# Hybrid layer: dilated attention, state-space branch, MLP, for prompt and samples

A Trainium2 kernel in Tile, and a series of changes to it. Each change is traced through the code, then its result is given.

Dense projections run as jobs on the tensor engine: weights are split into two float32r parts, three matmul groups accumulate into one of three `mm` PSUM tiles, and an `evac` writes the result to SBUF. Around them, Python generators in `sides` (attention units, biases, modulation, decode, state-space chunks) are advanced by `pump` once `clock` moves on; a side that yields `'wait'` passes the turn to the next. PE instructions keep the order in which the code issues them, since `tc.manual_schedule` names that engine, while other engines' ready work may be reordered. Each attention unit takes its Q, K and V from three `big` tiles in `qk[u % 2]` and pipelines `scores`, `tok`, `turn` and `values` over eight blocks through small pools of `st`, `o`, `kv`, `pt` and `ps` slots. Dependencies follow the order in which accesses are traced, and slots pass on when the last access of the earlier tile is done.

## The inputs

The reference program's inputs, by name, type and shape:

~~~text
x_prompt: float32 [1, 1024, 1024]
x_sample: float32 [8, 1, 1024]
cache_kv_g0: float32 [1, 8, 128, 2, 4, 64]
cache_kv_g1: float32 [1, 8, 512, 2, 4, 64]
cache_kv_g2: float32 [1, 8, 2048, 2, 4, 64]
state_ssm: float32 [1, 8, 32, 64, 128]
state_conv: float32 [1, 8, 3, 4096]
c_prompt: float32 [1, 1024]
c_sample: float32 [8, 1024]
rel_bias: float32 [32, 12]
w_ada: float32 [1, 1024, 6144]
b_ada: float32 [1, 6144]
norm1_g: float32 [1, 1024]
norm2_g: float32 [1, 1024]
w_in: float32 [1, 1024, 10528]
conv_w: float32 [1, 4, 4096]
conv_b: float32 [1, 4096]
dt_bias: float32 [1, 32]
a_log: float32 [1, 32]
d_skip: float32 [1, 32]
ssd_norm_g: float32 [1, 2048]
w_o_attn: float32 [1, 256, 1024]
w_o_ssd: float32 [1, 2048, 1024]
w_out: float32 [1, 1024, 1024]
w_up: float32 [1, 1024, 4096]
w_down: float32 [1, 4096, 1024]
final_g: float32 [1024]
~~~

## The kernel

This version passes the check below. Parts that the changes do not touch are left out, as marked.

~~~python
import math
from contextlib import ExitStack
import concourse.bass as bass
import concourse.tile as tile
from concourse import mybir
F32 = mybir.dt.float32
F32R = mybir.dt.float32r
I32 = mybir.dt.int32
AF = mybir.ActivationFunctionType
OP = mybir.AluOpType
AX = mybir.AxisListType
PSUM = bass.MemoryType.PSUM
DRAM = bass.MemoryType.DRAM
D = 1024
S = 1024
NB = 8
NT = S + NB
CH = [(0, 384), (384, 384), (768, 264)]
GROUPS = [(128, 1), (512, 4), (2048, 16)]
EPS = 1e-6
CKB = (19, 10)
Q_C, K_C, V_C, Z_C, X_C, B_C, C_C, DT_C, GA_C, GS_C = (
    0, 768, 1536, 2304, 4352, 6400, 7424, 8448, 8480, 9504)
R_BADA, R_N1, R_N2, R_CB, R_SG = 0, 48, 56, 64, 96
def dap(src, offset, ap):
    return bass.AP(tensor=src.tensor, offset=src.offset + offset, ap=ap)
def trunk(tc, I, O):
    nc = tc.nc
    ctx = ExitStack()
    with ctx:
        _trunk(ctx, tc, nc, I, O)
def _trunk(ctx, tc, nc, I, O):
    V, A, P, T = nc.vector, nc.scalar, nc.gpsimd, nc.tensor
    dma = nc.sync.dma_start
    ctx.enter_context(tc.manual_schedule(engines={mybir.EngineType.PE}))
    consts = ctx.enter_context(tc.tile_pool(name="consts", bufs=1))
    dram = ctx.enter_context(tc.tile_pool(name="dram", bufs=1, space=DRAM))
    psum = ctx.enter_context(tc.tile_pool(name="psum", bufs=1, space=PSUM))
    wp = ctx.enter_context(tc.tile_pool(name="wp", bufs=1))
    hp_ = ctx.enter_context(tc.tile_pool(name="hp", bufs=1))
    def ps_mm():
        return psum.tile([128, 512], F32, name="mm", tag="mm", bufs=3)
    def ps_():
        return psum.tile([128, 512], F32, name="ps", tag="ps", bufs=5)
    def h_tiles(halo=0):
        return tuple([[hp_.tile([128, nt + (halo if ci else 0)], F32R, name=p, tag=f"{p}{ci}", bufs=8)
                       for ci, (_, nt) in enumerate(CH)] for _ in range(8)] for p in ('hh', 'hl'))
    def chs(t):
        return [t[:, t0:t0 + nt] for t0, nt in CH]
# ... lines 50 to 54 left out
    def load_raw(src, r0, kt, c0, n, pool=None, bufs=None):
        if not pool:
            raws.append(raws.pop(0))
            pool, bufs = raws[-1]
        raw = pool.tile([128, 512], F32, name="wraw", tag="wraw", bufs=bufs)
        raw = raw[:, :kt * n].rearrange("p (a b) -> p a b", a=kt)
        cols = src.shape[1]
        lastw[0] = dma(raw, dap(src, r0 * cols + c0, [[cols, 128], [128 * cols, kt], [1, n]]))
        return raw
    def load_w(src, r0, kt, c0, n, side=False, into=None, raw=None):
# ... lines 65 to 68 left out
        elif side:
            hi = wp.tile([128, 256], F32R, name="shi", tag="shi", bufs=2)
            lo = wp.tile([128, 256], F32R, name="slo", tag="slo", bufs=2)
        else:
            hi = wp.tile([128, 512], F32R, name="whi", tag="whi", bufs=4)
            lo = wp.tile([128, 512], F32R, name="wlo", tag="wlo", bufs=4)
        hi, lo = (x[:, :kt * n].rearrange("p (a b) -> p a b", a=kt) for x in (hi, lo))
        A.copy(hi, raw)
        P.tensor_tensor(lo, raw, hi, op=OP.subtract)
        return hi, lo
    class Dense:
        def __init__(self, src, r0, c0, n, x, evac, pre=None, halo=0):
            self.a = (src, r0, c0, n, x, evac, pre)
            self.halo = halo
            self.units = self.raw = None
        def fetch(self, kt=4):
            if self.raw is None:
                src, r0, c0, n, x, *_ = self.a
                nk = self.nk = len(x[0]) if isinstance(x, tuple) else 8
                self.kt = kt
                self.raw = [load_raw(src, r0 + 128 * k, min(kt, nk - k), c0, n) for k in range(0, nk, kt)]
# ... lines 90 to 99 left out
        def steps(self):
            src, r0, c0, n, x, evac, pre = self.a
            if pre:
                pre()
            xh, xl = x if isinstance(x, tuple) else x()
            nk = len(xh)
            for ci, (t0, nt) in enumerate(CH):
                idle = 0
                while gated[0] and live[ci // 2] >= CKB[ci // 2] - 1 and idle < 20:
                    clock[0] += 1
                    idle = 0 if pump(2) else idle + 1
                ps = ps_mm()
                m = nt + (self.halo if ci else 0)
                for k in range(nk):
                    wh, wl = self.units[k]
                    a, b = xh[k][ci], xl[k][ci]
                    T.matmul(ps[:n, :m], wh, a, start=(k == 0), stop=False)
                    T.matmul(ps[:n, :m], wh, b, start=False, stop=False)
                    T.matmul(ps[:n, :m], wl, a, start=False, stop=(k == nk - 1))
                evac(ci, t0, nt, ps)
                yield
    sides = []
    live = [0, 0]
    gated = [0]
    clock = [0]
    def rest(n):
        t = clock[0] + n
        while clock[0] < t:
            yield 'wait'
    def pump(n):
        done = 0
        while n > 0:
            for g in list(sides):
                r = next(g, 'end')
                if r == 'end':
                    sides.remove(g)
                if r != 'wait':
                    break
            else:
                return done
            n -= 1
            done += 1
        return done
    def drain():
        while sides:
            clock[0] += 1
            pump(2)
    nxt = []
    def run(jobs, pace=0.0, after=None, ahead=1):
        credit = 0.0
        jobs = list(jobs)
        for i, job in enumerate(jobs):
            job.load()
            if i + 1 < len(jobs):
                jobs[i + 1].load()
            elif after is not None:
                after.load()
            for j in jobs[i + 2:i + 1 + ahead]:
                j.fetch()
            for _ in job.steps():
                clock[0] += 1
                credit += pace
                k = int(credit)
                credit -= k
                pump(k)
    cst = consts.tile([128, 257], F32, name="cst")
    dma(cst, I['c_masks'])
    ident, tri, ones = cst[:, :128], cst[:, 128:256], cst[:, 256:]
    vecT = consts.tile([128, 112], F32, name="vecT")
    cwT = consts.tile([128, 4, 32], F32, name="cwT")
    mod = consts.tile([128, 48, 9], F32, name="mod")
    cT = consts.tile([128, 8, 9], F32, name="cT")
    A1 = consts.tile([128, 8, 9], F32, name="A1")
    dtk = consts.tile([128, 9, 32], F32, name="dtk")
    acs = consts.tile([128, 8, 32], F32, name="acs")
    dcy = consts.tile([128, 8, 32], F32, name="dcy")
    cdk = consts.tile([128, 8, 32], F32, name="cdk")
    dsel = consts.tile([128, 16, 17], F32, name="dsel")
    att_d = dram.tile([3, 2, NT, 132], F32, name="att_d")
    xT_d = dram.tile([8, 128, NT], F32, name="xT_d")
    rep_d = dram.tile([12, 128, 384], F32, name="rep_d")
    qkv_d = dram.tile([3, 8, 768], F32, name="qkv_d")
    bc_d = dram.tile([8, 2, 8, 128], F32, name="bc_d")
    ac_d = dram.tile([2, 32, 1024], F32, name="ac_d")
    HALO = 4
# ... lines 185 to 187 left out
    def rsqrt_cols(y, v, t):
        V.tensor_scalar(y.bitcast(I32), v.bitcast(I32), -0.5, 1597463007.0, op0=OP.mult, op1=OP.add)
        for _ in range(3):
            V.tensor_tensor(t, v, y, op=OP.mult)
            V.scalar_tensor_tensor(t, t, -0.5, y, op0=OP.mult, op1=OP.mult)
            V.scalar_tensor_tensor(y, t, 1.5, y, op0=OP.add, op1=OP.mult)
    class Mod:
        def __init__(self, q, pool, bufs):
            self.q, self.pool, self.bufs = q, pool, bufs
            self.r = {}
        def raw(self, k):
            if k < 8:
                r = self.r[k] = self.pool.tile([128, 2048], F32, name="wada", tag="wada", bufs=self.bufs)
                lastw[0] = dma(r, dap(w_ada, 128 * k * 6 * D + 2048 * self.q, [[6 * D, 128], [1, 2048]]))
        def steps(self, slow=False):
            m = self.pool.tile([128, 512], F32, name="m4", tag="m4", bufs=1)
            P.memset(m, 0.0)
            for k in range(self.bufs):
                self.raw(k)
            if slow:
                yield from rest(2)
            ps = ps_() if slow else ps_mm()
            for k in range(8):
                for j in range(4):
                    T.matmul(ps[32 * j:32 * j + 9, :], cT[:, k, :], self.r[k][:, 512 * j:512 * (j + 1)],
                             start=(k == 0), stop=(k == 7))
                self.raw(k + self.bufs)
                yield from rest(2 if slow else 0)
            for j in range(4):
                sl = slice(32 * j, 32 * j + 9)
                (A.copy if j % 2 else V.tensor_copy)(m[sl], ps[sl])
            if slow:
                yield from rest(1)
            pt = ps_()
            for i in range(4):
                T.transpose(pt[:, i * 128:(i + 1) * 128], m[:, i * 128:(i + 1) * 128], ident)
            f0 = 16 * self.q
            V.tensor_tensor(mod[:, f0:f0 + 16, :].rearrange("p (j i) c -> p j i c", i=4),
                            pt.rearrange("p (i j c) -> p j i c", i=4, j=4)[:, :, :, :9],
                            vecT[:, R_BADA + f0:R_BADA + f0 + 16].rearrange("p (j i) -> p j i", i=4)[:, :, :, None]
                            .to_broadcast([128, 4, 4, 9]), op=OP.add)
            yield
    def rstd_cols(sq, scale, eps, pool):
        ps = ps_()
        for i in range(3):
            T.matmul(ps[:, i:i + 1], sq[:, i * 128:(i + 1) * 128], ones, start=True, stop=True)
        r = pool.tile([128, 3, 3], F32, name="rstd", tag="rstd", bufs=2)
        V.tensor_scalar(r[:, 1], ps[:, :3], scale, eps, op0=OP.mult, op1=OP.add)
        rsqrt_cols(r[:, 0], r[:, 1], r[:, 2])
        return r[:, 0]
    qk_cm = [tc.tile_pool(name="qka", bufs=1), tc.tile_pool(name="qkb", bufs=1, side="right")]
    qk = [qk_cm[0].__enter__(), None]
    dr_cm = tc.tile_pool(name="dr", bufs=1)
    dr = dr_cm.__enter__()
    dtraw = dr.tile([32, NT], F32, name="dtraw")
    def dt_evac(ci, t0, nt, ps):
        V.tensor_copy(dtraw[:, t0:t0 + nt], ps[:32, :nt])
    dj = Dense(w_in, 0, DT_C, 32, h_, dt_evac)
    p0_cm = tc.tile_pool(name="p0", bufs=1)
    p0 = p0_cm.__enter__()
    px_cm = tc.tile_pool(name="px", bufs=1)
    px = px_cm.__enter__()
    def xt_tile():
        return px.tile([128, 1024], F32, name="xt", tag="xt", bufs=5)
    c9 = xt_tile()[:9]
    dma(c9[0:1], I['c_prompt'])
    dma(c9[1:9], I['c_sample'])
    xt = []
    def load_x(ci):
        for j in range(3 * ci, 3 * ci + 3):
            x = xt_tile()
            if j < 8:
                dma(x, I['x_prompt'][0, j * 128:(j + 1) * 128, :])
            else:
                dma(x[:8], I['x_sample'].rearrange("b o d -> (b o) d"))
            xt.append(x)
    mod0 = Mod(0, p0, 3).steps()
    v1 = px.tile([112, 128], F32, name="v1")
# ... lines 266 to 270 left out
    v2 = px.tile([128, 128], F32, name="v2")
    dma(v2, I['conv_w'].rearrange("o k (a b) -> (o k a) b", b=128))
    ss = p0.tile([128, 9], F32, name="ss")
    V.memset(ss, 1.0)
    rs = p0.tile([128, 2, 9], F32, name="rs")
# ... lines 276 to 290 left out
    def make_x(ci):
        js = range(3 * ci, 3 * ci + 3)
        t0, nt = CH[ci]
        for j in js:
            n = 128 if j < 8 else 8
            junk = px.tile([128, 1024], mybir.dt.bfloat16, name="junk", tag="junk", bufs=1)
            A.activation(junk[:n], xt[j][:n], AF.Square, accum_out=ss[:n, j:j + 1])
        c3 = slice(3 * ci, 3 * ci + 3)
        V.tensor_scalar(ss[:, c3], ss[:, c3], 1.0 / D, EPS, op0=OP.mult, op1=OP.add)
        rsqrt_cols(rs[:, 0, c3], ss[:, c3], rs[:, 1, c3])
        st = {}
        for k in range(8):
            if k % 2 == 0:
                st[k] = st[k + 1] = px.tile([128, 2, 384], F32, name="xT", tag="xT", bufs=3)
            ps = ps_()
            for i, j in enumerate(js):
                n = 128 if j < 8 else 8
                T.transpose(ps[:, i * 128:i * 128 + n], xt[j][:n, k * 128:(k + 1) * 128], ident[:n, :n])
            A.copy(st[k][:, k % 2, :nt], ps[:, :nt])
            if k == 0:
                rb = ps_()
                for i, j in enumerate(js):
                    T.transpose(rb[:, i * 128:(i + 1) * 128], rs[:, 0, j:j + 1].to_broadcast([128, 128]), ident)
            x = xn[k, ci] = p0.tile([128, nt], F32, name="xn", tag=f"xn{ci}", bufs=8)
# ... lines 315 to 317 left out
    def make_h(ci):
        t0, nt = CH[ci]
        n = min(S, t0 + nt) - t0
        for k in range(8):
            x = xn[k, ci]
            V.tensor_scalar(x[:, :n], x[:, :n], A1[:, k, 0:1], mod[:, k, 0:1], op0=OP.mult, op1=OP.add)
            if nt > n:
                V.tensor_tensor(x[:, n:nt], x[:, n:nt], A1[:, k, 1:9], op=OP.mult)
                V.tensor_tensor(x[:, n:nt], x[:, n:nt], mod[:, k, 1:9], op=OP.add)
            A.copy(h_[0][k][ci], x)
            V.tensor_tensor(h_[1][k][ci], x, h_[0][k][ci], op=OP.subtract)
            if ci:
                for y, z in zip(hx_, h_):
                    A.copy(y[k][ci][:, :HALO], z[k][ci - 1][:, CH[ci - 1][1] - HALO:])
    make_x(0)
    for _ in mod0:
# ... lines 334 to 338 left out
    def ck(n=384, count=0, dt=F32):
        k = int(n <= 264)
        live[k] += count
        return ckp.tile([128, (384, 264)[k]], dt, name="ck", tag=f"ck{k}", bufs=CKB[k])
    def abig():
        return at.tile([128, NT], F32, name="big", tag="big", bufs=12)
    def bias_side():
        relb = dp.tile([33, 12], F32, name="relb")
# ... lines 347 to 349 left out
        for g in range(3):
            ohs.append(dp.tile([33, 384], F32, name="oh", tag="oh", bufs=2))
            dma(ohs[g], I['c_onehot'][:, g, :])
        yield from rest(2)
        for g in range(3):
            oh = ohs[g]
            for h in range(4 * g, 4 * g + 4):
                ps = ps_()
                T.matmul(ps[:, :384], relb[:, h:h + 1].to_broadcast([33, 128]), oh, start=True, stop=True)
                st = dp.tile([128, 384], F32, name="rep", tag="oh2", bufs=2)
                V.tensor_copy(st, ps[:, :384])
                dma(rep_d[h], st)
                repped.add(h)
                if h % 2:
                    yield from rest(1)
    def attn_jobs(u, tiles):
        g, t = divmod(u, 2)
        dil = GROUPS[g][1]
        jobs = []
        for w, c in enumerate((Q_C, K_C, V_C)):
            def pre():
                while u > 1 and ats[u - 2] in sides:
                    clock[0] += 1
                    pump(2)
                tiles.append(qk[u % 2].tile([128, NT], F32, name="big", tag="big", bufs=3))
            def evac(ci, t0, nt, ps, w=w):
                dst = tiles[w]
                n = min(S, t0 + nt) - t0
                i0 = t0 // dil
                o = dst[:, :S].rearrange("p (r i) -> p i r", r=dil)[:, i0:i0 + n // dil, :]
                i = ps[:, :n].rearrange("p (i r) -> p i r", r=dil)
                if w == 0:
                    A.mul(o, i, 0.125)
                elif w == 1:
                    A.copy(o, i)
                else:
                    V.tensor_copy(o, i)
                if nt > n:
                    if w == 0:
                        V.tensor_scalar(dst[:, S:], ps[:, n:nt], 0.125, None, op0=OP.mult)
                    else:
                        V.tensor_copy(dst[:, S:], ps[:, n:nt])
                    if w == 2:
                        tiles.append('made')
            jobs.append(Dense(w_in, 0, c + g * 256 + t * 128, 128, h_, evac, pre=pre))
        return jobs
    def attn_side(u, tiles):
        g, t = divmod(u, 2)
        while len(tiles) < 4 or 4 * g + 2 * t + 1 not in repped or (u and scored[u - 1] < 8):
            yield 'wait'
        win, dil = GROUPS[g]
        off = min(win, 2048)
        qt, kt, vt = tiles[:3]
        ko = O[f'kv_g{g}_prompt']
        bias = at.tile([128, 2, 256], F32, name="bias", tag="bias", bufs=2)
        h0 = 4 * g + 2 * t
# ... lines 406 to 417 left out
        def tok(j):
            kout = j == 7 if g == 0 else (j % 2 == 1 if g == 1 else True)
            kv = vtok[j] = at.tile([128, 2, 128], F32, name="kv", tag="kv", bufs=5)
            ps = ps_()
            T.transpose(ps[:, 128:256], vt[:, j * 128:(j + 1) * 128], ident)
            if not kout:
                A.copy(kv[:, 1, :], ps[:, 128:256])
                return
            T.transpose(ps[:, 0:128], kt[:, j * 128:(j + 1) * 128], ident)
            A.copy(kv.rearrange("p k c -> p (k c)"), ps[:, :256])
            if g == 0:
                dma(dap(ko, t * 128, [[512, 128], [256, 2], [1, 128]]), kv)
            elif g == 1:
                dma(dap(ko, (j // 2) * 512 + t * 128, [[4 * 512, 128], [256, 2], [1, 128]]), kv)
            else:
                for r in range(2):
                    dma(dap(ko, (2 * j + r) * 512 + t * 128, [[16 * 512, 64], [256, 2], [1, 128]]),
                        kv[r * 64:(r + 1) * 64])
        def scores(j):
            nk = 128 * len(kbs[j])
            b0 = 128 if (g < 2 and nk == 128) else 0
            st = sts[j] = at.tile([128, 2, 256], F32, name="st", tag="st", bufs=4)
            o = os_[j] = at.tile([128, 132], F32, name="o", tag="o", bufs=4)
            lm = o[:, 128:132]
            nm = at.tile([128, 2], F32, name="nm", tag="nm", bufs=2)
            ps = [ps_(), ps_()]
            for hb in range(2):
                T.matmul(ps[hb][:, :nk], qt[hb * 64:(hb + 1) * 64, j * 128:(j + 1) * 128],
                         kt[hb * 64:(hb + 1) * 64, kbs[j][0] * 128:kbs[j][0] * 128 + nk],
                         start=True, stop=True)
            for hb in range(2):
                V.tensor_tensor_reduce(st[:, hb, :nk], ps[hb][:, :nk], bias[:, hb, b0:b0 + nk], 1.0, -3e38,
                                       OP.add, OP.max, lm[:, 2 + hb:3 + hb])
            V.tensor_scalar(nm, lm[:, 2:4], -1.0, None, op0=OP.mult)
            for hb in range(2):
                A.activation(st[:, hb, :nk], st[:, hb, :nk], AF.Exp, bias=nm[:, hb:hb + 1],
                             accum_out=lm[:, hb:hb + 1])
        def turn(j):
            ps = ps_()
            n = len(kbs[j])
            for kb in range(n):
                for hb in range(2):
                    i = 2 * kb + hb
                    T.transpose(ps[:, i * 128:(i + 1) * 128], sts[j][:, hb, kb * 128:(kb + 1) * 128], ident)
            pt = pts[j] = at.tile([128, 4, 128], F32, name="pt", tag="pt", bufs=2)
            (A.copy if j % 2 else V.tensor_copy)(pt.rearrange("p a b -> p (a b)")[:, :256 * n], ps[:, :256 * n])
        def values(j):
            ps = ps_()
            n = len(kbs[j])
            for hb in range(2):
                for kb in range(n):
                    T.matmul(ps[:, hb * 64:(hb + 1) * 64], pts[j][:, 2 * kb + hb, :],
                             vtok[kbs[j][kb]][:, 1, hb * 64:(hb + 1) * 64],
                             start=(kb == 0), stop=(kb == n - 1))
            o = os_[j]
            V.tensor_copy(o[:, :128], ps[:, :128])
            base = u * NT * 132
            if g == 0:
                dma(dap(att_d, base + j * 128 * 132, [[132, 128], [1, 132]]), o)
            elif g == 1:
                dma(dap(att_d, base + ((j // 2) + (j % 2) * 512) * 132, [[4 * 132, 128], [1, 132]]), o)
            else:
                for r in range(2):
                    dma(dap(att_d, base + (2 * j + r) * 132, [[16 * 132, 64], [1, 132]]),
                        o[r * 64:(r + 1) * 64])
        yield from rest(1)
        for j in range(11):
            if j < 8:
                scores(j)
                tok(j)
                scored[u] = j + 1
            if j == 0:
                row = at.tile([8, 3, 128], F32, name="row", tag="row", bufs=1)
                ps = ps_()
                for w in range(3):
                    T.transpose(ps[:8, w * 128:(w + 1) * 128], tiles[w][:, S:], ident)
                V.tensor_copy(row.rearrange("p k c -> p (k c)"), ps[:8, :384])
                dma(dap(qkv_d, g * 8 * 768 + t * 128, [[768, 8], [256, 3], [1, 128]]), row)
                dma(dap(O[f'kv_g{g}_sample'], (off - 1) * 512 + t * 128, [[off * 512, 8], [256, 2], [1, 128]]),
                    row[:, 1:3, :])
                rowed.add(u)
            if 2 <= j < 10:
                turn(j - 2)
            if j >= 3:
                values(j - 3)
            yield from rest(1)
    rowed, repped, scored = set(), set(), [0] * 6
    def decode_attn(g):
        while 2 * g + 1 not in rowed:
            yield 'wait'
        yield from rest(1)
        win, dil = GROUPS[g]
        off = min(win, 2048)
        cache = I[f'cache_kv_g{g}']
        row = dc.tile([8, 3, 256], F32, name="row", tag="row", bufs=1)
        dma(row.rearrange("p k c -> p (k c)"), qkv_d[g])
        bd = dc.tile([8, 4, 129], F32, name="bd", tag="bd", bufs=1)
        dma(bd, dap(rep_d, g * 4 * 128 * 384 + 127, [[384, 8], [128 * 384, 4], [1, 129]]))
        sc = dc.tile([128, 4, 8], F32, name="sc", tag="sc", bufs=1)
        for b in range(8):
            qb = dc.tile([128, 256], F32, name="qb", tag="qb", bufs=2)
            dma(qb, dap(qkv_d, (g * 8 + b) * 768, [[0, 128], [1, 256]]))
            kc = dc.tile([128, 256], F32, name="kc", tag="kc", bufs=4)
# ... lines 521 to 526 left out
        sm = dc.tile([8, 4, 129], F32, name="sm", tag="sm", bufs=1)
        so_ = dc.tile([8, 2, 132], F32, name="so_", tag="so_", bufs=1)
        tm = dc.tile([8, 4, 64], F32, name="tm", tag="tm", bufs=1)
        tv = tm.rearrange("p h d -> p (h d)")
        sn = dc.tile([8, 8], F32, name="sn", tag="sn", bufs=1)
# ... lines 532 to 538 left out
        mx = dc.tile([8, 4], F32, name="mx8", tag="mx8", bufs=1)
# ... lines 540 to 549 left out
        pd = dc.tile([128, 8, 4], F32, name="pd", tag="pd", bufs=1)
# ... lines 551 to 554 left out
        def fetch(b):
            if b < 8:
                vcs[b] = dc.tile([128, 256], F32, name="vc", tag="kc", bufs=4)
                dma(vcs[b], dap(cache, b * off * 512 + 256, [[dil * 512, 128], [1, 256]]))
# ... lines 559 to 567 left out
        uT = dc.tile([128, 2, 8], F32, name="uT", tag="uT", bufs=1)
# ... lines 569 to 583 left out
    def dt_side(dp):
        raw = dtraw
        sel = dp.tile([32, 144], F32, name="sel")
        dma(sel, I['c_sel'])
        bdt = dp.tile([128, 2, 32], F32, name="bdt")
        dma(bdt[:, 0, :], dap(I['dt_bias'], 0, [[0, 128], [1, 32]]))
        dma(bdt[:, 1, :], dap(I['a_log'], 0, [[0, 128], [1, 32]]))
        r17 = dp.tile([32, 17], F32, name="r17")
# ... lines 592 to 597 left out
        x = dp.tile([128, 9, 32], F32, name="x")
# ... lines 599 to 602 left out
        u = dp.tile([128, 9, 32], F32, name="u")
        t = dp.tile([128, 9, 32], F32, name="t")
        t2 = dp.tile([128, 9, 32], F32, name="t2")
        p = dp.tile([128, 9, 32], F32, name="p")
# ... lines 607 to 633 left out
        es = dp.tile([8, 32], F32, name="es")
        A.activation(es, a[:8, 8, :], AF.Exp)
        yield from rest(1)
        for i in range(2):
            ar = dp.tile([32, 2, 512], F32, name="ar", tag="ar", bufs=1)
# ... lines 639 to 648 left out
        r16 = dp.tile([32, 16, 17], F32, name="r16")
# ... lines 650 to 661 left out
    def acc_tiles():
        return [accp.tile([128, NT], F32, name="acc", tag="acc", bufs=8) for _ in range(8)]
    def z_jobs(gi, tl):
        jobs = []
        for t in range(2):
            tl['z'].append([None] * 3)
            def evac(ci, t0, nt, ps, t=t):
                dst = tl['z'][t][ci] = ck(nt, 1)
                th = sa.tile([128, 384], F32, name="th", tag="th", bufs=2)
                A.activation(th[:, :nt], ps[:, :nt], AF.Tanh, scale=0.5)
                V.scalar_tensor_tensor(dst[:, :nt], th[:, :nt], 1.0, ps[:, :nt], op0=OP.add, op1=OP.mult)
                tl['nz'] += 1
            jobs.append(Dense(w_in, 0, Z_C + gi * 256 + t * 128, 128, h_, evac))
        return jobs
    def x_jobs(gi, tl):
        chans = [gi * 256, gi * 256 + 128, 2048 + gi * 128, 3072 + gi * 128]
        st = {}
        def fin():
# ... lines 680 to 682 left out
            for p, parts in enumerate((((chans[0], 0, 256),), ((chans[2], 0, 128), (chans[3], 128, 128)))):
                t = sa.tile([11, 256], F32, name="tail", tag="tail", bufs=2)
                A.copy(t, pt[:11, p * 256:(p + 1) * 256])
                for lo, o, n in parts:
                    dma(cpr[:, lo:lo + n], t[0:3, o:o + n])
# ... lines 688 to 690 left out
        for i, ch in enumerate(chans):
            f = ch // 128
            tl['x'].append([None] * 3)
            def evac(ci, t0, nt, ps, i=i, f=f):
                n = min(S, t0 + nt) - t0
                w = [cwT[:, k, f:f + 1] for k in range(4)]
                bias = vecT[:, R_CB + f:R_CB + f + 1]
                x0 = HALO if ci else 0
                acc = ck(nt, 1)
                A.activation(acc[:, :n], ps[:, x0:x0 + n], AF.Identity, bias=bias, scale=w[3])
                for k in range(3):
                    d = 3 - k
                    o = 0 if ci else d
                    V.scalar_tensor_tensor(acc[:, o:n], ps[:, x0 + o - d:x0 + n - d], w[k], acc[:, o:n],
                                           op0=OP.mult, op1=OP.add)
                if nt > n:
                    V.scalar_tensor_tensor(acc[:, n:nt], ps[:, x0 + n:x0 + nt], w[3], cvs[:, f, :],
                                           op0=OP.mult, op1=OP.add)
                    if i == 0:
                        st['last'] = sa.tile([128, 4, 11], F32, name="last", tag="last", bufs=2)
                    A.copy(st['last'][:, i, :], ps[:, x0 + n - 3:x0 + nt])
                th = sa.tile([128, 384], F32, name="th", tag="th", bufs=2)
                A.activation(th[:, :nt], acc[:, :nt], AF.Tanh)
                V.scalar_tensor_tensor(acc[:, :nt], th[:, :nt], 1.0, acc[:, :nt], op0=OP.add, op1=OP.mult)
                tl['x'][i][ci] = acc
                tl['nx'] += 1
# ... lines 717 to 719 left out
    def ssd_sides(gi, tl):
        X, Z = tl['x'], tl['z']
        hs = slice(4 * gi, 4 * gi + 4)
        def at_(i, c):
            return X[i][c // 3][:, (c % 3) * 128:(c % 3) * 128 + 128]
        sam = slice(256, 264)
        def decode():
            while tl['nx'] < 12:
                yield 'wait'
            yield from rest(1)
            tl['fin']()
            yield from rest(1)
            rb = sa.tile([11, 256], F32, name="rb", tag="tail", bufs=2)[:8].rearrange("p (k n) -> p k n", k=2)
# ... lines 733 to 738 left out
            def load(bh):
                if bh > 3:
                    return
                bc = sd.tile([128, 2, 2, 128], F32, name="bc", tag="bc", bufs=2)
                dma(bc, dap(bc_d, gi * 2048 + bh * 256, [[0, 128], [1024, 2], [128, 2], [1, 128]]))
                hs_ = []
                for t in range(2):
                    r0 = bh * 2 * 262144 + (4 * gi + 2 * t) * 8192
                    hst = sd.tile([128, 2, 128], F32, name="hst", tag="hst", bufs=3)
# ... lines 748 to 752 left out
            for bh in range(4):
                load(bh + 1)
                bc, hs_ = got[bh]
                for t, (r0, hst) in enumerate(hs_):
                    ds = dsel[:, 2 * gi + t, :]
                    dx = sd.tile([128, 8], F32, name="dx", tag="dx", bufs=2)
                    xcol = X[t][2][:, 256 + 2 * bh:258 + 2 * bh]
                    V.tensor_tensor(dx[:, :2], xcol, ds[:, 2 * bh:2 * bh + 2], op=OP.mult)
                    for i in range(2):
                        tmp = sd.tile([128, 128], F32, name="tmp", tag="tmp", bufs=3)
# ... lines 763 to 771 left out
        A_, S_ = {}, {}
        D_ = {}
        def load(c):
            if c > 7:
                return
            ar = D_[c] = sd.tile([128, 4, 128], F32, name="ar", tag="ar", bufs=3)
            dma(ar, dap(ac_d, 4 * gi * 1024 + c * 128, [[0, 128], [1024, 4], [1, 128]]))
        def prep(c):
            ar = D_.pop(c)
            er = None
            if c:
                er = sd.tile([128, 2, 128], F32, name="er", tag="er", bufs=2)
# ... lines 784 to 791 left out
            xd = sd.tile([128, 4, 64], F32, name="xd", tag="xd", bufs=2)
            xw = sd.tile([128, 4, 64], F32, name="xw", tag="xw", bufs=2)
            bt = sd.tile([128, 128], F32, name="bt", tag="bt", bufs=2)
            cb = sd.tile([128, 128], F32, name="cb", tag="cb", bufs=1)
            V.tensor_tensor(xd, pt[:, :256].rearrange("p (h d) -> p h d", h=4),
                            dtk[:, c, hs, None].to_broadcast([128, 4, 64]), op=OP.mult)
            A.copy(bt, pt[:, 256:384])
            V.tensor_tensor(xw, pt[:, :256].rearrange("p (h d) -> p h d", h=4),
                            dcy[:, c, hs, None].to_broadcast([128, 4, 64]), op=OP.mult)
# ... lines 801 to 807 left out
        def state(c):
# ... lines 809 to 811 left out
            st = S_[c] = sd.tile([128, 256], F32, name="state", tag="state", bufs=3)
# ... lines 813 to 817 left out
            else:
                A.copy(st, pst[:, :256])
        def out(c):
            ar, er, xd, xw, bt = A_[c]
# ... lines 822 to 839 left out
        def sums(ci):
            nt = CH[ci][1]
            sq = sq_[ci] = [sd.tile([128, 384], F32, name="sq", tag="sq", bufs=2) for _ in range(2)]
# ... lines 843 to 848 left out
        def rstd(ci):
            rs_[ci] = rstd_cols(sq_[ci][0], 1.0 / 256, 4 * EPS, sd)
        def norm(ci):
# ... lines 852 to 855 left out
            for t in range(2):
                y = X[t][ci][:, :nt]
                V.scalar_tensor_tensor(y, y, vecT[:, R_SG + 2 * gi + t:R_SG + 2 * gi + t + 1],
                                       ps[:, :nt], op0=OP.mult, op1=OP.mult)
                hi_[t, ci] = ck(nt, dt=F32R)[:, :nt]
                lo_[t, ci] = ck(nt, dt=F32R)[:, :nt]
                A.copy(hi_[t, ci], y)
                P.tensor_tensor(lo_[t, ci], y, hi_[t, ci], op=OP.subtract)
        def project():
            w = {}
            def fetch(f):
                if f < 8:
                    w[f] = load_w(w_os, gi * 256, 2, f * 128, 128, side=True)
            fetch(0)
            yield from rest(1)
            for f in range(8):
                fetch(f + 1)
                hi, lo = w[f]
                for ci, (t0, nt) in enumerate(CH):
# ... lines 875 to 880 left out
                    if gi == 0:
                        A.copy(sacc[f][:, t0:t0 + nt], ps[:, :nt])
                    else:
                        V.tensor_tensor(sacc[f][:, t0:t0 + nt], ps[:, :nt], sacc[f][:, t0:t0 + nt], op=OP.add)
# ... lines 885 to 887 left out
        def chunks():
            while gi and tls[gi - 1]['c'] < 8:
                yield 'wait'
            for c in range(3):
                load(c)
            while tl['nx'] < 12:
                yield 'wait'
            yield from rest(1)
            prep(0)
# ... lines 897 to 914 left out
            fin = sd.tile([128, 2, 128], F32, name="fin", tag="er", bufs=2)
            A.copy(fin, ps[:, :256].rearrange("p (t n) -> p t n", t=2))
            dma(dap(O['ssm_prompt'], 4 * gi * 8192, [[128, 128], [16384, 2], [1, 128]]), fin)
            yield
        def finish_():
            for ci in range(3):
                while tl['c'] < min(8, 3 * ci + 3) or tl['nz'] < 6 or (ci == 2 and not tl['dec']):
                    yield 'wait'
                yield from rest(1)
                sums(ci)
# ... lines 925 to 931 left out
    def finish(gens):
        idle = 0
        while any(g in sides for g in gens):
            clock[0] += 1
            idle = 0 if pump(2) else idle + 1
            assert idle < 50
    tls = [dict(z=[], x=[], nz=0, nx=0, c=0, dec=0) for _ in range(8)]
# ... lines 939 to 941 left out
    wt = [p0.tile([128, 2048], F32R, name="wada", tag="wada", bufs=3) for _ in range(2)]
# ... lines 943 to 951 left out
    for ci in range(3):
        for i, g in enumerate(gens):
            next(g)
            clock[0] += 1
            if i == 0 and ci < 2:
                make_h(ci + 1)
            if i == 1 and ci == 0:
                make_x(2)
                px_cm.__exit__(None, None, None)
    p0_cm.__exit__(None, None, None)
    at_cm = tc.tile_pool(name="at", bufs=1, side="right")
    at = at_cm.__enter__()
    dc_cm = tc.tile_pool(name="dc", bufs=1, side="right")
    dc = dc_cm.__enter__()
    qk[1] = qk_cm[1].__enter__()
    dp_cm = tc.tile_pool(name="dt", bufs=1)
    dp = dp_cm.__enter__()
    dts = dt_side(dp)
    mods = (x for q in (1, 2) for x in Mod(q, dp, 2).steps(True))
    sides.extend([dts, bias_side(), mods])
    ats = [attn_side(u, atl[u]) for u in range(6)]
    sides.extend(ats)
    sides.append(x for g in range(3) for x in decode_attn(g))
    run([x for u in range(1, 6) for x in aj[u]], pace=4.0)
    finish([dts, mods])
    dp_cm.__exit__(None, None, None)
    dr_cm.__exit__(None, None, None)
    finish(ats[:5])
    qk_cm[0].__exit__(None, None, None)
    ck_cm = tc.tile_pool(name="ck", bufs=1)
    ckp = ck_cm.__enter__()
    sa_cm = tc.tile_pool(name="sa", bufs=1)
    sa = sa_cm.__enter__()
    cvs = sa.tile([128, 32, 8], F32, name="cvs")
    def conv_side():
# ... lines 987 to 994 left out
        for f0 in (0, 16):
# ... lines 996 to 1000 left out
            pv = ps[:, :384].rearrange("p (i b k) -> p i k b", i=16, k=3)
            fs = slice(f0, f0 + 16)
            c, t = (sa.tile([128, 384], F32, name="th", tag="th", bufs=2)[:, :128]
                    .rearrange("p (i b) -> p i b", i=16) for _ in range(2))
# ... lines 1005 to 1011 left out
            yield
    sides.insert(0, conv_side())
    next(sides[0])
    zj0 = z_jobs(0, tls[0])
    run(x_jobs(0, tls[0]), after=zj0[0], pace=4)
# ... lines 1017 to 1020 left out
    sd_cm = tc.tile_pool(name="sd", bufs=1)
    sd = sd_cm.__enter__()
    accp = ctx.enter_context(tc.tile_pool(name="accp", bufs=1, side="right"))
# ... lines 1024 to 1026 left out
    for gi in range(8):
        if gi:
            main = main + z_jobs(gi, tls[gi])
        if gi < 7:
            main = main + x_jobs(gi + 1, tls[gi + 1])
        sides.extend(ssd_sides(gi, tls[gi]))
    run(main, pace=4.0)
    tas = {}
    def ga_job(f):
        def ev(ci, t0, nt, ps):
            t = tas[f, ci] = ck(nt, 1)
            A.activation(t[:, :nt], ps[:, :nt], AF.Tanh, scale=0.5)
        return Dense(w_in, 0, GA_C + f * 128, 128, h_, ev)
    def gs_job(f):
        def ev(ci, t0, nt, ps):
            t = ck(nt)
            A.activation(t[:, :nt], ps[:, :nt], AF.Tanh, scale=0.5)
            s = sacc[f][:, t0:t0 + nt]
            V.scalar_tensor_tensor(s, t[:, :nt], 1.0, s, op0=OP.add, op1=OP.mult)
        return Dense(w_in, 0, GS_C + f * 128, 128, h_, ev)
# ... lines 1047 to 1052 left out
    mg_cm = tc.tile_pool(name="mg", bufs=1)
# ... lines 1054 to 1058 left out
    ath = [mg.tile([128, NT], F32R, name=f"ath{t}") for t in range(2)]
    atlo = [mg.tile([128, NT], F32R, name=f"atl{t}") for t in range(2)]
    at2 = tuple([chs(t) for t in x] for x in (ath, atlo))
    def merge():
        ms = {}
        def load(j):
            n = 128 if j < 8 else 8
            m = ms[j] = mg.tile([128, 3, 2, 132], F32, name="m", tag="m", bufs=3)
            dma(m[:n].rearrange("p g t c -> p (g t) c"),
                dap(att_d, j * 128 * 132, [[132, n], [NT * 132, 6], [1, 132]]))
        def weigh(j):
            n = 128 if j < 8 else 8
            m = ms[j]
            mx = mg.tile([128, 2, 2], F32, name="mx", tag="mx", bufs=2)
            e = mg.tile([128, 3, 2, 2], F32, name="e", tag="e", bufs=2)
            w = mg.tile([128, 3, 2, 2], F32, name="w", tag="w", bufs=2)
# ... lines 1075 to 1088 left out
        def turn(j):
# ... lines 1090 to 1094 left out
            for t in range(2):
                sl = slice(j * 128, j * 128 + n)
                A.copy(ath[t][:, sl], ps[:, t * 128:t * 128 + n])
                V.tensor_tensor(atlo[t][:, sl], ps[:, t * 128:t * 128 + n], ath[t][:, sl], op=OP.subtract)
        for j in range(12):
            if j < 9:
# ... lines 1101 to 1106 left out
    def oa_job(f):
        def ev(ci, t0, nt, ps):
# ... lines 1109 to 1111 left out
            P.tensor_tensor(s, s, t, op=OP.add)
            A.copy(g_[0][f][ci], s)
            V.tensor_tensor(g_[1][f][ci], s, g_[0][f][ci], op=OP.subtract)
            if ci == 2:
                oa_done.append(f)
        return Dense(w_oa, 0, f * 128, 128, at2, ev)
    def add_gated(x, t0, nt, ps, gate):
        n = min(S, t0 + nt) - t0
        V.scalar_tensor_tensor(x[:, t0:t0 + n], ps[:, :n], gate[:, 0:1], x[:, t0:t0 + n],
                               op0=OP.mult, op1=OP.add)
        if nt > n:
            tm = consts.tile([128, 8], F32, name="gtmp", tag="gtmp", bufs=2)
            V.tensor_tensor(tm, ps[:, n:nt], gate[:, 1:9], op=OP.mult)
            V.tensor_tensor(x[:, S:], x[:, S:], tm, op=OP.add)
    def wo_job(f):
        def ev(ci, t0, nt, ps):
            add_gated(x1[f], t0, nt, ps, mod[:, 16 + f, :])
            sl = slice(t0, t0 + nt)
            if f == 0:
                A.activation(ssq[ci][:, :nt], x1[f][:, sl], AF.Square)
            else:
                sq = ck(nt)
                A.activation(sq[:, :nt], x1[f][:, sl], AF.Square)
                V.tensor_tensor(ssq[ci][:, :nt], ssq[ci][:, :nt], sq[:, :nt], op=OP.add)
            wo_n[ci] += 1
        return Dense(w_out, 0, f * 128, 128, lambda: g_, ev)
    def xT_side():
        for f in range(8):
            while len(oa_done) <= f:
                yield 'wait'
            yield from rest(1)
            dma(x1[f], xT_d[f])
            yield
    sides.append(merge())
    oa = [oa_job(f) for f in range(8)]
    mgs = list(sides)[-1]
    run(gs, pace=3.0)
    finish([mgs])
# ... lines 1150 to 1152 left out
    wo = [wo_job(f) for f in range(8)]
    sides.append(xT_side())
    run(oa, pace=0.7, after=wo[0])
    drain()
    n2_cm = tc.tile_pool(name="n2", bufs=1, side="right")
    n2 = n2_cm.__enter__()
    ssq = [n2.tile([128, 384], F32, name=f"ssq{i}") for i in range(3)]
    wo_n = [0, 0, 0]
    def norm2(ci):
        t0, nt = CH[ci]
        sl = slice(t0, t0 + nt)
        n = min(S, t0 + nt) - t0
        while wo_n[ci] < 8:
            yield 'wait'
        if nt < 384:
            V.memset(ssq[ci][:, nt:], 0.0)
# ... lines 1169 to 1174 left out
        for f in range(8):
            t = n2.tile([128, 384], F32, name="ht", tag="ht", bufs=3)
            V.tensor_tensor(t[:, :nt], x1[f][:, sl], ps[:, :nt], op=OP.mult)
            A.activation(t[:, :n], t[:, :n], AF.Identity, bias=mod[:, 24 + f, 0:1], scale=A2[:, f, 0:1])
            if nt > n:
                V.tensor_tensor(t[:, n:nt], t[:, n:nt], A2[:, f, 1:9], op=OP.mult)
                V.tensor_tensor(t[:, n:nt], t[:, n:nt], mod[:, 24 + f, 1:9], op=OP.add)
            (A.copy if f % 2 else V.tensor_copy)(uh[f][ci], t[:, :nt])
            (V if f % 2 else P).tensor_tensor(ul[f][ci], t[:, :nt], uh[f][ci], op=OP.subtract)
        yield
    def run_by_chunk(jobs, pace, after=()):
        gens = [j.steps() for j in jobs]
        after = list(after)
        for ci in range(3):
            for i, g in enumerate(gens):
                next(g)
                if ci and after:
                    after.pop(0).load()
                clock[0] += 1
                pump(pace)
    def up_job(f, x, i):
        def ev(ci, t0, nt, ps):
            dh, dl = x[0][i], x[1][i]
            sl = slice(t0, t0 + nt)
            r = ml.tile([128, 384], F32, name="r", tag="r", bufs=3)
            A.activation(r[:, :nt], ps[:, :nt], AF.Relu)
            V.tensor_tensor(r[:, :nt], r[:, :nt], r[:, :nt], op=OP.mult)
            A.copy(dh[:, sl], r[:, :nt])
            V.tensor_tensor(dl[:, sl], r[:, :nt], dh[:, sl], op=OP.subtract)
# ... lines 1204 to 1223 left out
    ml_cm = tc.tile_pool(name="ml", bufs=1)
# ... lines 1225 to 1241 left out
    def down_job(blk, f, x):
        def ev(ci, t0, nt, ps):
            add_gated(x1[f], t0, nt, ps, mod[:, 40 + f, :])
        return Dense(w_dn, blk * 512, f * 128, 128, x, ev)
    for blk in range(8):
        x = xs[blk]
        for i, n in enumerate(("dh", "dl")):
            x[i].extend(ml.tile([128, NT], F32R, name=n, tag=n, bufs=6) for _ in range(4))
# ... lines 1250 to 1258 left out
    with tc.tile_pool(name="fn", bufs=1) as fn:
        fgb = ml.tile([128, NT], F32R, name="dh", tag="dh", bufs=6).bitcast(F32)[:, :1024]
        jk = ml.tile([128, NT], F32R, name="dl", tag="dl", bufs=6).bitcast(F32)
# ... lines 1262 to 1264 left out
        def out_rows(j):
            n = 128 if j < 8 else 8
            return n, slice(j * 128, j * 128 + n)
        def turn(j, f0, f1, ps=None, c0=0):
            n, sl = out_rows(j)
            if j not in rows:
                rows[j] = fn.tile([128, 1024], F32, name="xo", tag="xo", bufs=3)
# ... lines 1272 to 1275 left out
            def evac(acc):
                w = (f1 - f0) * 128
                A.activation(jk[:n, :w], ps[:n, c0:c0 + w], AF.Square, accum_out=acc[:n])
                V.tensor_tensor(rows[j][:n, f0 * 128:f1 * 128], ps[:n, c0:c0 + w],
                                fgb[:n, f0 * 128:f1 * 128], op=OP.mult)
            return evac
        def put(j, r):
            n, sl = out_rows(j)
            o = O['y_prompt'][0, sl, :] if j < 8 else O['y_sample'].rearrange("b o d -> (b o) d")
            if j == 7:
                A.mul(rows[j][:n], rows[j][:n], r[:n])
            else:
                V.tensor_scalar(rows[j][:n], rows[j][:n], r[:n], None, op0=OP.mult)
            dma(o, rows[j][:n])
        def final(ci):
            s2 = fn.tile([128, 6, 3], F32, name="s2", tag="s2", bufs=2)
            V.memset(s2[:, :3], 1.0)
            js = range(3 * ci, 3 * ci + 3)
            for f0, f1 in ((0, 4), (4, 8)) if ci < 2 else ((0, 4), (4, 6), (6, 8)):
                while dn[ci] < f1:
                    yield 'wait'
                yield from rest(int(f1 < 8))
                p = (f0 + 1) // 3
# ... lines 1299 to 1359 left out
_INS = ['x_prompt', 'x_sample', 'cache_kv_g0', 'cache_kv_g1', 'cache_kv_g2', 'state_ssm', 'state_conv',
# ... lines 1361 to 1363 left out
_OUTS = {
# ... lines 1365 to 1372 left out
def kernel(**inputs):
# ... lines 1374 to 1379 left out
    I = {n: nc.dram_tensor(n, a.shape, mybir.dt.from_np(a.dtype), kind="ExternalInput").ap()
         for n, a in arrays.items()}
    O = {n: nc.dram_tensor(n, s, F32, kind="ExternalOutput").ap() for n, s in _OUTS.items()}
# ... lines 1383 to 1387 left out
~~~

## The check

Each version is built for the chip and then run in the instruction-level simulator with its race detector on. The run must end, and the outputs must be finite and agree with the reference within bounds. A version can fail by a data race (a PSUM bank conflict among them), a semaphore race, a deadlock, NaN or inf, wrong values, a read of memory that it has not written, or a refusal by the build. The simulator fills memory that was never written with NaN and refuses most reads of bytes that still belong to an earlier tile. Tile gives a tile its slot at its first write; tiles of one tag take their slots in the order in which the code first writes them, while other ready work may be reordered; a deadlock over slots is found when the kernel is built.

## Change 1, to the kernel above

~~~diff
--- before.py
+++ after.py
@@ -212,10 +212,13 @@
                     T.matmul(ps[32 * j:32 * j + 9, :], cT[:, k, :], self.r[k][:, 512 * j:512 * (j + 1)],
                              start=(k == 0), stop=(k == 7))
                 self.raw(k + self.bufs)
-                yield from rest(2 if slow else 0)
-            for j in range(4):
-                sl = slice(32 * j, 32 * j + 9)
-                (A.copy if j % 2 else V.tensor_copy)(m[sl], ps[sl])
+                if slow:
+                    yield from rest(2)
+                else:
+                    yield
+            m = self.pool.tile([128, 512], F32, name="m4", tag="m4", bufs=1)
+            V.tensor_copy(m[:, :256], ps[:, :256])
+            A.copy(m[:, 256:], ps[:, 256:])
             if slow:
                 yield from rest(1)
             pt = ps_()
@@ -247,8 +250,11 @@
     p0 = p0_cm.__enter__()
     px_cm = tc.tile_pool(name="px", bufs=1)
     px = px_cm.__enter__()
+    WADA = 4
     def xt_tile():
         return px.tile([128, 1024], F32, name="xt", tag="xt", bufs=5)
+    def xT_tile(dt=F32):
+        return px.tile([128, 768 if dt == F32 else 1024], dt, name="xT", tag="xT", bufs=4)
     c9 = xt_tile()[:9]
     dma(c9[0:1], I['c_prompt'])
     dma(c9[1:9], I['c_sample'])
~~~

The change makes the fast path of `Mod.steps` yield after each `k`, takes a second `m4` tile after the matmuls, fills it by two full-height copies of `ps`, and adds the unused `WADA` and `xT_tile`. Two things are to be checked: whether every row of `ps` that the copies read has been written, and whether the second `m` can take the single `m4` slot from the memset one.

For each `k` and `j` a matmul writes `ps[32 * j:32 * j + 9, :]`. That covers partitions 0–8, 32–40, 64–72 and 96–104, which is 36 of 128 rows. No other printed line writes this `ps`. The Trainium skill's page on PSUM says that a matmul leaves the data on the inactive partitions of a written quadrant untouched, so the other 92 rows have no writer. `V.tensor_copy(m[:, :256], ps[:, :256])` and `A.copy(m[:, 256:], ps[:, 256:])` read all 128 rows.

The first `m` has one access, `P.memset(m, 0.0)`. Its release waits only for that, so the second `m` takes the single `m4` slot at its first copy. The zeros lie in the other `m`, never in `ps`. `WADA` and `xT_tile` are unused, and `for _ in mod0:` takes the generator on through its new yields.

The break is at the copies. The fast path, `mod0`, comes first, so they read rows 9 to 31 of an `mm` tile that was never written there. That `mod` takes only `[:, :, :, :9]` afterwards does not undo this read.

Verdict: it reads memory that it has not written, or goes out of bounds.

Result: the version read memory that it had not written, or went out of bounds.

~~~text
RuntimeError: Attempt to read data for psum tensor mm_282 (id: 12) accessed memory that's partially uninitialized
~~~

## Change 2, to the kernel above

~~~diff
--- before.py
+++ after.py
@@ -359,7 +359,6 @@
                 st = dp.tile([128, 384], F32, name="rep", tag="oh2", bufs=2)
                 V.tensor_copy(st, ps[:, :384])
                 dma(rep_d[h], st)
-                repped.add(h)
                 if h % 2:
                     yield from rest(1)
     def attn_jobs(u, tiles):
@@ -368,9 +367,6 @@
         jobs = []
         for w, c in enumerate((Q_C, K_C, V_C)):
             def pre():
-                while u > 1 and ats[u - 2] in sides:
-                    clock[0] += 1
-                    pump(2)
                 tiles.append(qk[u % 2].tile([128, NT], F32, name="big", tag="big", bufs=3))
             def evac(ci, t0, nt, ps, w=w):
                 dst = tiles[w]
@@ -394,9 +390,9 @@
             jobs.append(Dense(w_in, 0, c + g * 256 + t * 128, 128, h_, evac, pre=pre))
         return jobs
     def attn_side(u, tiles):
+        while len(tiles) < 4:
+            yield 'wait'
         g, t = divmod(u, 2)
-        while len(tiles) < 4 or 4 * g + 2 * t + 1 not in repped or (u and scored[u - 1] < 8):
-            yield 'wait'
         win, dil = GROUPS[g]
         off = min(win, 2048)
         qt, kt, vt = tiles[:3]
@@ -485,7 +481,6 @@
             if j < 8:
                 scores(j)
                 tok(j)
-                scored[u] = j + 1
             if j == 0:
                 row = at.tile([8, 3, 128], F32, name="row", tag="row", bufs=1)
                 ps = ps_()
~~~

The change removes the wait for `ats[u - 2]` in `pre`, stops filling `repped` and `scored`, and starts each `attn_side` once `tiles` has four entries. Two things are to be checked: whether `rep_d` is written for a unit's heads before `attn_side` reads them for `bias`, and whether the `big` slots of `qk[u % 2]` free up without needing PE instructions that are issued later.

`sides.extend([dts, bias_side(), mods])` precedes the units, and `pump` moves to the next side whenever one yields `'wait'`. On its first turn `bias_side` stops in `yield from rest(2)`, before any `dma(rep_d[h], st)`. `mods` stops in its own `rest(2)`, so `ats[0]` gets its first turn in the same pass. The `run` starts at unit 1, so unit 0's projections and its `'made'` are already traced and `len(tiles)` is 4. `attn_side(0)` goes on to `rest(1)`, and `scores(0)`, which reads `bias`, is issued one tick later. Heads 0 and 1 reach `rep_d` two ticks after the start. The load of `bias` is traced ahead of that write and depends on no write at all: it takes `rep_d` rows that nothing has filled, NaN here.

Unit 0 reads its `big` tiles in `scores` at ticks 2 to 9, and unit 2's first matmuls are step 10. Unit 1 reads at ticks 10 to 17, and unit 3 begins at step 19. Those slots are free in time, so the NaN from `rep_d` decides.

Verdict: it produces NaN or inf.

Result: the version produced NaN or inf.

~~~text
NonfiniteError: rep_d_85 has 65536 nan elements, 100%
~~~

## Change 3, to the kernel above

~~~diff
--- before.py
+++ after.py
@@ -368,9 +368,6 @@
         jobs = []
         for w, c in enumerate((Q_C, K_C, V_C)):
             def pre():
-                while u > 1 and ats[u - 2] in sides:
-                    clock[0] += 1
-                    pump(2)
                 tiles.append(qk[u % 2].tile([128, NT], F32, name="big", tag="big", bufs=3))
             def evac(ci, t0, nt, ps, w=w):
                 dst = tiles[w]
@@ -395,7 +392,7 @@
         return jobs
     def attn_side(u, tiles):
         g, t = divmod(u, 2)
-        while len(tiles) < 4 or 4 * g + 2 * t + 1 not in repped or (u and scored[u - 1] < 8):
+        while len(tiles) < 4 or 4 * g + 2 * t + 1 not in repped:
             yield 'wait'
         win, dil = GROUPS[g]
         off = min(win, 2048)
@@ -485,7 +482,6 @@
             if j < 8:
                 scores(j)
                 tok(j)
-                scored[u] = j + 1
             if j == 0:
                 row = at.tile([8, 3, 128], F32, name="row", tag="row", bufs=1)
                 ps = ps_()
@@ -501,7 +497,7 @@
             if j >= 3:
                 values(j - 3)
             yield from rest(1)
-    rowed, repped, scored = set(), set(), [0] * 6
+    rowed, repped = set(), set()
     def decode_attn(g):
         while 2 * g + 1 not in rowed:
             yield 'wait'
~~~

The change removes the wait for `ats[u - 2]` in `pre` and the `scored` list, so `attn_side` waits only for `tiles` and `repped`. Two things are to be checked: whether the `kv`, `st`, `o` and `pt` slots suffice for every interleaving of units in PE order, and whether the `big` slots of `qk[u % 2]` are released before unit `u`'s evacuations must have them.

Count ticks from the first `pump` of the `run` over units 1 to 5. `bias_side` leaves `rest(2)` at tick 3 and adds head 1, so unit 0 starts and issues `scores(j)` at tick 4 + j. Unit 1's nine steps end at tick 9, so its `scores(0)` comes at tick 10. Once unit 0's `values(5)` has run at tick 12, the four `o` slots hold unit 0's 6, 7 and unit 1's 0, 1. For a window of 128, `values(6)` reads blocks 5 and 6, so the five `kv` slots hold unit 0's 5, 6, 7 and unit 1's 0, 1.

At tick 12 unit 1's `scores(2)` leaves two `ps` tiles waiting for `o`, and `tok(2)` one waiting for `kv`. At tick 13 unit 0's `turn(7)` leaves one waiting for `pt`, held by unit 0's 6 and unit 1's 0. The slow `Mod` holds the fifth `ps` from tick 3 to 19. `values(6)` needs a sixth; only it frees those slots, since unit 1's `values(0)` stands behind it on PE.

Unit 0's `big` reads end at tick 11, with steps 10 and 11 parked in two of three `mm` tiles. That place holds; the circle through `ps` does not open.

Verdict: it deadlocks.

Result: the version deadlocked.

~~~text
DeadlockException: Deadlock detected!
Tile m4_2443 (needed by I-2444, InstMemset from kernel.py::204) is waiting for a slot of tag 'm4' (without tag= or offset=, a tile's tag is its name) of pool 'dt' (bufs=1); all of that tag's slots are held by m4_1117.
Tile bd_3070 (needed by I-3071, InstDMACopy from kernel.py::511) is waiting for a slot of tag 'bd' (without tag= or offset=, a tile's tag is its name) of pool 'dc' (bufs=1); all of that tag's slots are held by bd_1811.
Tile whi_2139 (needed by I-2141, InstTensorCopy from kernel.py::76) is waiting for a slot of tag 'whi' (without tag= or offset=, a tile's tag is its name) of pool 'wp' (bufs=4); all of that tag's slots are held by whi_1640, whi_1644, whi_1904, whi_1908.
[cut]
~~~

## Change 4, to the kernel above

~~~diff
--- before.py
+++ after.py
@@ -368,9 +368,6 @@
         jobs = []
         for w, c in enumerate((Q_C, K_C, V_C)):
             def pre():
-                while u > 1 and ats[u - 2] in sides:
-                    clock[0] += 1
-                    pump(2)
                 tiles.append(qk[u % 2].tile([128, NT], F32, name="big", tag="big", bufs=3))
             def evac(ci, t0, nt, ps, w=w):
                 dst = tiles[w]
~~~

The change removes the loop in `pre` that pumps the sides until `ats[u - 2]` has finished, so unit `u` takes its `big` tile at once. Two things are to be checked: whether the last reads of unit `u - 2`'s `big` tiles precede, in PE order, any matmul that depends on their release, and whether the three `mm` tiles keep being evacuated while an `evac` waits for a slot.

Count ticks from the first `pump` of the `run` over units 1 to 5, one per step. Head 1 is in `repped` at tick 3, so unit 0 issues `scores` and `tok` at ticks 4 to 11. The `scored[u - 1] < 8` test starts unit 1 at tick 11, reading at 12 to 19; unit 2 reads at 20 to 27 and unit 3 at 28 to 35. `scores`, `tok` and the `row` transposes are the readers of `big`. Unit 2's steps are 10 to 18, unit 3's 19 to 27, unit 4's 28 to 36, unit 5's 37 to 45.

So steps 10 and 11 are issued before unit 0's last reads, and step 19 before unit 1's. Units 4 and 5 begin after the reads that they need.

The evacuations of steps 10 and 11 wait in two of the three `mm` tiles. Step 12 takes the third. By then `scores(7)` and `tok(7)` stand ahead on PE and draw on `ps`, a separate tag, so unit 0's Q tile is released and step 13 finds an `mm` slot. Step 19 parks one tile only. No matmul needs a release that stands behind it.

Verdict: it passes the check.

Result: the version passed the check.

## Change 5, on top of change 4

~~~diff
--- before.py
+++ after.py
@@ -392,7 +392,7 @@
         return jobs
     def attn_side(u, tiles):
         g, t = divmod(u, 2)
-        while len(tiles) < 4 or 4 * g + 2 * t + 1 not in repped or (u and scored[u - 1] < 8):
+        while len(tiles) < 4 or 4 * g + 2 * t + 1 not in repped:
             yield 'wait'
         win, dil = GROUPS[g]
         off = min(win, 2048)
~~~

The change drops the `scored[u - 1] < 8` condition from the wait in `attn_side`, in a version whose `pre` already takes `big` tiles without waiting for `ats[u - 2]`. Two things are to be checked: whether interleaved units can share the `kv`, `st`, `o` and `pt` slots in the fixed PE order, and whether each `big` slot's last reader precedes the PE work that needs the slot's next tile.

In ticks of the `run` over units 1 to 5, head 1 enters `repped` at tick 3 and unit 0 issues `scores(6)` and `scores(7)` at ticks 10 and 11. Unit 1 is complete at step 9, and with the condition gone its `scores(0)` and `scores(1)` fall in the same two ticks. Once unit 0's `values(5)` has run at tick 12, these four blocks fill the four `o` slots. Their `kv` tiles and unit 0's block 5, which `values(6)` still reads for a window of 128, fill the five `kv` slots. `st` is not short: `turn(6)` frees one at tick 12.

At tick 12 unit 1's `scores(2)` and `tok(2)` write three `ps` tiles that cannot be evacuated. `turn(0)` takes the second `pt` beside unit 0's `pt` 6. At tick 13 `turn(7)` of unit 0 fills a fourth `ps`, stuck for a `pt`; the slow `Mod` keeps the fifth until tick 19. Next on PE is `values(6)`, which needs a `ps` and alone would free `o` 6, `kv` 5 and `pt` 6. It waits for itself.

The `big` readers of unit 0 end at tick 11, while steps 10 and 11 park two of three `mm` tiles, so that place holds.

Verdict: it deadlocks.

Result: the version deadlocked.

~~~text
DeadlockException: Deadlock detected!
Tile m4_2443 (needed by I-2444, InstMemset from kernel.py::204) is waiting for a slot of tag 'm4' (without tag= or offset=, a tile's tag is its name) of pool 'dt' (bufs=1); all of that tag's slots are held by m4_1117.
Tile bd_3070 (needed by I-3071, InstDMACopy from kernel.py::512) is waiting for a slot of tag 'bd' (without tag= or offset=, a tile's tag is its name) of pool 'dc' (bufs=1); all of that tag's slots are held by bd_1811.
Tile whi_2139 (needed by I-2141, InstTensorCopy from kernel.py::76) is waiting for a slot of tag 'whi' (without tag= or offset=, a tile's tag is its name) of pool 'wp' (bufs=4); all of that tag's slots are held by whi_1640, whi_1644, whi_1904, whi_1908.
[cut]
~~~

## Change 6, to the kernel above

~~~diff
--- before.py
+++ after.py
@@ -395,7 +395,7 @@
         return jobs
     def attn_side(u, tiles):
         g, t = divmod(u, 2)
-        while len(tiles) < 4 or 4 * g + 2 * t + 1 not in repped or (u and scored[u - 1] < 8):
+        while len(tiles) < 4 or 4 * g + 2 * t + 1 not in repped:
             yield 'wait'
         win, dil = GROUPS[g]
         off = min(win, 2048)
~~~

The change drops the `scored[u - 1] < 8` condition, so `attn_side` for unit `u` may start before unit `u - 1` has issued all its scores. Two things are to be checked: whether the wait for `ats[u - 2]` in `pre` still ends with the `big` tiles free, and whether the `kv`, `st`, `o` and `pt` slots suffice for two units interleaved in PE order.

Unit 2's `pre` runs after unit 1's ninth step, at tick 9 of the `run`, and loops `clock[0] += 1` and `pump(2)` while `ats[0] in sides`. When it ends, every read of unit 0's `big` tiles is traced ahead of unit 2's first matmul. That place holds.

The loop itself supplies ticks 10 onwards. Unit 0 started at tick 3 with head 1 in `repped`, so it issues `scores(6)` and `scores(7)` at ticks 10 and 11. Unit 1, made at tick 9, issues `scores(0)` and `scores(1)` beside them. Once unit 0's `values(5)` has run at tick 12, these four blocks fill the four `o` slots, and the five `kv` slots are full too: unit 0's 5, 6, 7 and unit 1's 0, 1, as `values(6)` reads blocks 5 and 6.

Unit 1's `scores(2)` at tick 12 strands two `ps` tiles without an `o`, and `tok(2)` one without a `kv`. Unit 0's `turn(7)` at tick 13 strands a fourth, both `pt` slots being held by unit 0's 6 and unit 1's 0. The slow `Mod` holds the fifth from tick 3 to 19. `values(6)`, next on PE and the only one to free these, finds no `ps`.

Verdict: it deadlocks.

Result: the version deadlocked.

~~~text
DeadlockException: Deadlock detected!
Tile m4_2233 (needed by I-2234, InstMemset from kernel.py::204) is waiting for a slot of tag 'm4' (without tag= or offset=, a tile's tag is its name) of pool 'dt' (bufs=1); all of that tag's slots are held by m4_1117.
Tile bd_3033 (needed by I-3034, InstDMACopy from kernel.py::515) is waiting for a slot of tag 'bd' (without tag= or offset=, a tile's tag is its name) of pool 'dc' (bufs=1); all of that tag's slots are held by bd_1758.
Tile whi_2148 (needed by I-2150, InstTensorCopy from kernel.py::76) is waiting for a slot of tag 'whi' (without tag= or offset=, a tile's tag is its name) of pool 'wp' (bufs=4); all of that tag's slots are held by whi_1423, whi_1427, whi_1640, whi_1644.
[cut]
~~~
